# A change to a kernel

A Trainium2 kernel in raw Bass. Each change is traced through the code before it is run; then its result is given, and at the end why.

## The inputs

From the reference program:

~~~python
D_MODEL = 1024
BATCH = 1
SEQ = 256
DEPTH = 2
N_META = 16
GRID_W = 64
Q_BLOCK = 128
HEAD_DIM = 64
A_HEADS = D_MODEL // 256
A_VDIM = 2 * HEAD_DIM
B_HEADS = D_MODEL // 128
B_KV_HEADS = 2
C_HEADS = D_MODEL // 64
C_KV_HEADS = 2
WINDOW = 128
D_FF = 4 * D_MODEL
REL_BUCKETS = 32
REL_MAX_DIST = 128
REL_HEADS = A_HEADS + C_HEADS
ROPE_THETA = 10000.0
ROPE_AXIS_DIM = HEAD_DIM // 2
EPS = 1e-6
NEG_INF = -1e30
N_EVEN = (DEPTH + 1) // 2
N_ODD = DEPTH // 2
A_Q = A_HEADS * 2 * HEAD_DIM
A_K = A_HEADS * 2 * HEAD_DIM
A_V = A_HEADS * A_VDIM
B_Q = B_HEADS * HEAD_DIM
B_K = B_KV_HEADS * HEAD_DIM
B_V = B_KV_HEADS * HEAD_DIM
EVEN_SPLITS = (A_Q, A_Q + A_K, A_Q + A_K + A_V, A_Q + A_K + A_V + B_Q, A_Q + A_K + A_V + B_Q + B_K)
EVEN_IN = A_Q + A_K + A_V + B_Q + B_K + B_V
EVEN_MIX = A_HEADS * A_VDIM + B_HEADS * HEAD_DIM
C_Q = C_HEADS * HEAD_DIM
C_K = C_KV_HEADS * HEAD_DIM
ODD_SPLITS = (C_Q, C_Q + C_K)
ODD_IN = C_Q + 2 * C_K
ODD_MIX = C_HEADS * HEAD_DIM
def setup_inputs(seed=0):
    out = dict(first_inputs(seed))
    for name, value in second_inputs(seed + 1).items():
        if name != "x":
            out[name + "_2"] = value
    return out
def setup_inputs(seed=0):
    import zlib
    import numpy as np
    out = dict(_drawn_inputs(seed))
    spreads = {}
    factors = {'qk_norm': 2.93,
     'sinks': 8.0,
     'kv_norm_2': 4.58,
     'attn_norm_2': 8.0,
     'router_group_b_2': 6.098,
     'router_expert_b_2': 8.0}
    for name, (base, spread) in spreads.items():
        noise = np.random.default_rng([zlib.crc32(name.encode()), seed]).standard_normal(out[name].shape)
        drawn = base * np.exp(spread * noise) if base else spread * noise
        out[name] = __import__('jax').numpy.asarray(drawn.astype(out[name].dtype))
    for name, factor in factors.items():
        out[name] = (out[name] * factor).astype(out[name].dtype)
    return out
~~~

## The kernel

This version passes the check below. Parts that the changes do not touch are left out, as marked.

~~~python
import math
from contextlib import ExitStack
import numpy as np
import concourse.bass as bass
from concourse import mybir
F32 = mybir.dt.float32
F32R = mybir.dt.float32r
I32 = mybir.dt.int32
ALU = mybir.AluOpType
ACT = mybir.ActivationFunctionType
AX = mybir.AxisListType
P = 128
D = 1024
KC = D // P
META, REAL = 16, 256
T0 = META + REAL
EPS = 1e-6
SLOTS = 6
DENSE_SLOTS = 4
AHEAD = 3
TILE = 4096
DH = 64
A_HEADS, C_HEADS = 4, 16
BUCKETS = 32
NREL = 2 * T0 - 1
TW = 416
RET_H = 4
EXPERTS = 16
HALF = 64
OVER = 8
PAIRS = (EXPERTS + OVER) // 2
FFB = 8
NEG = -1e30
CONST = {}
# ... lines 35 to 42 left out
NCONST = _at
GAINS = ["norm_attn0", "norm_mlp0", "norm_attn1", "norm_mlp1", "norm_final", "ret_norm", "ffn0", "kv_norm",
         "attn_norm", "ffn1", "final2"]
SUBLN, QG, KG = 8 * len(GAINS), 8 * len(GAINS) + 1, 8 * len(GAINS) + 2
NGAIN = 8 * len(GAINS) + 3
IN0 = (3, 4, 0, 1, 2)
DENSE = ([("in0", j) for j in IN0] + [("out0", j) for j in range(2)]
# ... lines 50 to 57 left out
    def put(name, a):
        c[:, CONST[name][0]:CONST[name][1]] = a
# ... lines 60 to 113 left out
def program(nc, A, out, dbg=None):
    ctx = ExitStack()
    def sb(name, shape, dt=F32):
        return ctx.enter_context(nc.sbuf_tensor(name, shape, dt))
    def sem(name):
        return ctx.enter_context(nc.semaphore(name))
# ... lines 120 to 122 left out
        before = {}
# ... lines 124 to 137 left out
    def plan_quarter(name, j, q, full):
        quarter_of[name, j, q] = len(quarters)
        quarters.append((name, j, q))
        read.append(full)
    def plan_columns(name, n, by, per, j, q):
        plan_next((name, n), by, parts=per)
        for c in range(per):
            plan_quarter(TILE_NAME.get(name, name), j, q + c, uses[name, n]["full"] - per + 1 + c)
        uses[name, n]["quarter"] = len(quarters) - per
    def plan_next(key, by, n=1, parts=1):
        if turn[0] % 8 + n > 8:
            turn[0] = 0
        b = turn[0] % 8
        turn[0] += n
        plan(key, by, *range(b, b + n), parts=parts)
    def plan_norm(i):
        plan_next(("norm", i), "act")
    TILE_NAME = {"in1k": "in1", "ret_qk": "ret_in", "ret_g": "ret_in", "mk": "kv", "mq": "wq"}
# ... lines 156 to 176 left out
    def attention_steps(units, ahead):
        steps = []
        for s in range(len(units) + ahead):
            if s < len(units):
                steps.append(("scores", s))
            if s >= ahead:
                u = s - ahead
                steps.append(("turn", u))
                if u >= 1 and units[u][0] != units[u - 1][0]:
                    steps.append(("pv", units[u - 1][0]))
        steps.append(("pv", units[-1][0]))
        return steps
# ... lines 189 to 210 left out
    MLP = [dict(nu=4, nd=8, dq=2, T=T0, c0=0), dict(nu=2, nd=4, dq=1, T=REAL, c0=META)]
    def mlp_full(l, what, b, q, parts=0):
        m = MLP[l]
        per = 4 + 4 * m["dq"]
        if what == "up":
            return b * per + (m["full"] + 4 - per + q + 1)
        return b * per + (m["full"] + 8 + m["dq"] * (q + 1) - parts)
    def mlp_full_any(l, what, b, q, parts=0):
        if what == "up" and b == 0:
            return MLP[l]["full"] + q + 1
        return mlp_full(l, what, b, q, parts) - (4 if what == "down" and b == FFB - 1 else 0)
    def mlp_tiles():
        return [("up", 0)] + [x for b in range(FFB - 1) for x in (("up", b + 1), ("down", b))] + [("down", FFB - 1)]
# ... lines 224 to 270 left out
    def plan_moe(l):
# ... lines 272 to 278 left out
        plan_next(("slotw", l), "dve")
        uses["moe", l, "entry"] = dict(before={e: max(n for f, n in last_on if f == e) for e in
                                               {x[0] for x in last_on}})
        for b in range(4):
# ... lines 283 to 314 left out
    for n, key in enumerate(DENSE):
# ... lines 316 to 323 left out
        if key == ("ret_out", 3) or key == ("wo", 1):
            l = 0 if key[0] == "ret_out" else 1
            uses["moe", l, "tiles"] = list(holder)
            holder = [("moe", l)] * DENSE_SLOTS
            recent = [0, 3, 1, 2]
    PLAIN = {("in0", 2): ("va", 2), ("in0", 4): ("vb", 2), ("in1", 2): ("vc", 2),
             **{("kv", 2 + j): ("mv", j, 1) for j in range(2)}}
    def tile_free(key):
        if key in PLAIN:
            return psum_full, uses[PLAIN[key]]["full"]
        return wl_ready, quarter_of[key[0], key[1], 3] + 1
    with nc.sbuf_tensor("ring", [P, SLOTS, TILE], F32) as ring:
        pass
    sb("ring_dense", [P, DENSE_SLOTS * TILE])
    wh = sb("weight_high", [P, 4, P * KC], F32R)
    wl = sb("weight_low", [P, 4, P * KC], F32R)
# ... lines 340 to 343 left out
    SW = T0 + 1
    with nc.sbuf_tensor("ret_low", [P, 2 * KC, REAL], F32R) as yl:
        pass
    with nc.sbuf_tensor("xh_region", [P, 2 * 2 * SW + 3 * 2 * P], F32) as window:
        pass
    xh = sb("x_high", [P, KC, T0], F32R)
    with nc.sbuf_tensor("x_low", [P, KC, T0], F32R) as xl:
# ... lines 351 to 354 left out
    ARENA = 13312
    MLP_AT, GATE_AT = C_HEADS * TW + 2 * 4 * T0, 8192
    with nc.sbuf_tensor("before_hidden", [P, MLP_AT], F32):
        with nc.sbuf_tensor("hidden_high", [P, 2, 4, T0], F32R) as hh, \
             nc.sbuf_tensor("hidden_low", [P, 2, 4, T0], F32R) as hl:
            pass
    with nc.sbuf_tensor("before_gate", [P, GATE_AT], F32):
        with nc.sbuf_tensor("ret_high", [P, 2 * KC, REAL], F32R) as yh:
            pass
    EXPERT_AT = ARENA - 2048 - REAL
    with nc.sbuf_tensor("before_experts", [P, EXPERT_AT], F32):
        with nc.sbuf_tensor("results_high", [P, D], F32R) as yeh, \
             nc.sbuf_tensor("results_low", [P, D], F32R) as yel, \
             nc.sbuf_tensor("slot_token", [P, REAL], F32R) as oht:
# ... lines 369 to 371 left out
    def const(name, *dims):
        a = cst[:, CONST[name][0]:CONST[name][1]]
        return a.rearrange("p (a b) -> p a b", a=dims[0]) if dims else a
    def slot(s, k=8):
        return ring[:, s, :].rearrange("p (k n) -> p k n", k=k)
    pos = [0]
    def area(n, *dims, at=None):
# ... lines 379 to 391 left out
    def tiny(n, *dims):
        a = spos[0]
        spos[0] += n
        assert spos[0] <= 448
        v = small[:, a:a + n]
        if len(dims) == 2:
            v = v.rearrange("p (a b) -> p a b", a=dims[0])
        if len(dims) == 3:
            v = v.rearrange("p (a b c) -> p a b c", a=dims[0], b=dims[1])
        return v
# ... lines 402 to 409 left out
    S = sq[:, :, :].rearrange("p a b -> p (a b)")[:, 0:6 * SW].rearrange("p (u m w) -> p u m w", u=3, m=2)
# ... lines 411 to 488 left out
    router = sb("router", [P, 2, 180])
    rw = [router[:, l, 0:160].rearrange("p (k n) -> p k n", k=8) for l in range(2)]
    rbias = [router[:, l, 160:180] for l in range(2)]
    sinks = tiny(16)
    lamv = tiny(4 * 64, 4, 64)
    lamt = tiny(2 * 64, 2, 64)
    lam2 = tiny(2)
    neg_lam = tiny(1)
    nm = tiny(4, 2, 2)
    nms = tiny(4, 2, 2)
    rsum = tiny(4, 2, 2)
    rinv = tiny(4, 2, 2)
    ratio = tiny(1)
    warm = tiny(1)
    psum = ctx.enter_context(nc.psum_tensor("psum", [P, 8, 512], F32))
    def query_column(q):
        return T0 - 1 + q
    def keys_of(tile_, at):
        return tile_[..., at - T0 + 1:at + 1][..., ::-1]
    psum_full, act_drained, dve_drained = sem("psum_full"), sem("act_drained"), sem("dve_drained")
    drained = {"act": act_drained, "dve": dve_drained}
    w_full = [sem(f"w_full{s}") for s in range(DENSE_SLOTS)]
    x_loaded, const_loaded, small_loaded = sem("x_loaded"), sem("const_loaded"), sem("small_loaded")
    oneh_loaded, tables_loaded, gains_loaded = sem("oneh_loaded"), sem("tables_loaded"), sem("gains_loaded")
    relrow_ready, relrow_saved, bias_a_loaded, bias_c_loaded = (sem("relrow_ready"), sem("relrow_saved"),
                                                               sem("bias_a_loaded"), sem("bias_c_loaded"))
    sq_ready, xn_ready, h_normed = sem("sq_ready"), sem("xn_ready"), sem("h_normed")
    dve_chain, act_chain = sem("dve_chain"), sem("act_chain")
    headsq_ready, qk_normed, rope_done = sem("headsq_ready"), sem("qk_normed"), sem("rope_done")
    lam_exp, lam_prod, eps_set, zero_col = sem("lam_exp"), sem("lam_prod"), sem("eps_set"), sem("zero_col")
    max_ready, exp_done, probs_ready = sem("max_ready"), sem("exp_done"), sem("probs_ready")
    biasm_ready, scored = sem("biasm_ready"), sem("scored")
    subsq_ready, sub_done = sem("subsq_ready"), sem("sub_done")
    hid_ready, hh_ready, hl_ready = sem("hid_ready"), sem("hh_ready"), sem("hl_ready")
    wh_ready, wl_ready = sem("wh_ready"), sem("wl_ready")
    xh_ready, xl_ready = sem("xh_ready"), sem("xl_ready")
    ret_rot, ret_sT, ret_osq, ret_y = sem("ret_rot"), sem("ret_sT"), sem("ret_osq"), sem("ret_y")
    xq_ready = sem("xq_ready")
    mmax, mexp, mprob = sem("mmax"), sem("mexp"), sem("mprob")
    gexp_in, gexp, eexp_in, eexp = sem("gexp_in"), sem("gexp"), sem("eexp_in"), sem("eexp")
    sel_ready, route_ready = sem("sel_ready"), sem("route_ready")
    rows_in, slotw_in = sem("rows_in"), sem("slotw_in")
    moe = [dict((n, sem(f"moe{l}_{n}")) for n in
                ("pe", "onehot", "xe_act", "xe_dve", "oht", "silu", "hidden", "turned", "y_high", "y_low", "zeroed",
                 "chain"))
           for l in range(2)]
    moe_w = [[sem(f"moe{l}_w{s}") for s in range(SLOTS)] for l in range(2)]
    out_ready, out_saved = sem("out_ready"), sem("out_saved")
    def from_use(name, per):
        return lambda c: (dve_drained, uses[name, c // per]["drained"])
    def from_mlp(l):
        m = MLP[l]
        per = KC // m["nd"]
        return lambda c: (dve_drained, m["dve"] + m["nd"] * (FFB - 1) + c // per + 1)
    def from_moe(l):
        return lambda c: (dve_drained, uses["moe_acc", l, c // 2]["drained"])
    NORMS = [
        (0, T0, 0, lambda c: (x_loaded, 16)), (0, T0, 1, from_use("out0", 1)), (0, T0, 2, from_mlp(0)),
        (META, REAL, 3, from_use("out1", 2)), (META, REAL, 4, from_mlp(1)),
        (META, REAL, 5, lambda c: (h_normed, 8)), (META, REAL, 6, lambda c: (dve_drained, uses["ret_out", 4 + c // 2]["drained"])),
        (META, REAL, 7, from_moe(0)), None, (META, REAL, 9, from_use("wo", 2)), (META, REAL, 10, from_moe(1)),
    ]
    sq_base, xn_base, a, b = {}, {}, 0, 0
    for i, n in enumerate(NORMS):
        if n is None:
            continue
        sq_base[i], xn_base[i] = a, b
        a += 8
        if i not in (4, 10):
            b += 8
    SPLITS = ["norm0", "att0", "norm1", "norm2", "att1", "norm3", "norm5", "ret", "norm7", "xq", "moba"]
    split_base, a = {}, 0
    for name in SPLITS:
        split_base[name] = a
        a += 16 if name == "ret" else 8
    def quarter_view(key, q):
        name, j = key
        if name == "ret_in" and 4 <= j < 8:
            return slot(tile[key]["slot"])[:, 2 * q:2 * q + 2, :]
        down = name.startswith("mlp") and (j == 2 * FFB - 1 or (j > 0 and j % 2 == 0))
        k = 4 if down else 8
        return slot(tile[key]["slot"], k)[:, :, TILE // k // 4 * q:TILE // k // 4 * (q + 1)]
    def split_view(w, key, c):
        k = quarter_view(key, 0).shape[1]
        return w[:, c % 4, :].rearrange("p (k n) -> p k n", k=k)
    def quarters_of(key):
        if key[0] == "ret_v":
            return 4
        return 2 if key[0] in ("in1", "out1", "ret_qk", "ret_g", "ret_out", "mk", "mq", "wo") else 1
    def mlp_read(l, x, i):
        m = MLP[l]
        return i * (8 + 8 * m["dq"]) + (read[m["quarter"] + x + 16] - (8 + 8 * m["dq"]))
    block = ctx.enter_context(nc.Block())
    @block.sync
    def _(sp):
        def load(key, pairs=None):
            t = tile[key]
            if t["after"] is not None:
                if t["after"][0] == "moe":
                    sp.wait_ge(moe[t["after"][1]]["pe"], pairs * 6 + pe_read[t["slot"] % 3])
                else:
                    sp.wait_ge(*tile_free(t["after"]))
            sp.dma_start(ring[:, t["slot"], :], A["w_dense"][t["n"], :, :]).then_inc(w_full[t["slot"]], 16)
        def load_mlp(l):
            name = f"mlp{l}"
            for j in range(4):
                load((name, j))
            first = tile[name, 0]["n"]
            with sp.Fori(1, FFB // 2) as i:
                for j in range(4):
                    sp.wait_ge(wl_ready, i * 16 + (MLP[l]["quarter"] + 4 * j + 4 - 16))
                    sp.dma_start(ring[:, mlp_slots[name][j], :],
                                 A["w_dense"][bass.ds(i * 4 + (first + j), 1), :, :].rearrange("a p n -> p (a n)")
                                 ).then_inc(w_full[mlp_slots[name][j]], 16)
        def load_experts(l):
            held = uses["moe", l, "tiles"]
            def take_slot(s):
                sp.wait_ge(*(tile_free(held[s]) if s < DENSE_SLOTS else (psum_full, read[segment_end[l] - 1])))
            def load_pair(wait, row):
                for w in range(3):
                    for x in range(2):
                        s = 3 * x + w
                        wait(s)
                        sp.dma_start(ring[:, s, :],
                                     A["w_expert"][l, bass.ds(row(x) + w, 1), :, :].rearrange("a p n -> p (a n)")
                                     ).then_inc(moe_w[l][s], 16)
            for w in range(3):
                for x in range(2):
                    take_slot(3 * x + w)
                    sp.dma_start(ring[:, 3 * x + w, :], A["w_expert"][l, 3 * x + w, :, :]).then_inc(
                        moe_w[l][3 * x + w], 16)
            def taken(p):
                return lambda s: sp.wait_ge(moe[l]["pe"], p * 6 + pe_read[s % 3])
            with sp.Fori(1, EXPERTS // 2 - 1) as p:
                load_pair(taken(p), lambda x: p * 6 + 3 * x)
            sp.wait_ge(route_ready, l + 1)
            pairs = sp.value_load(pairs_i[0:1, 0:1], min_val=EXPERTS // 2, max_val=PAIRS)
            with sp.Fori(EXPERTS // 2 - 1, pairs) as p:
                e = [sp.value_load(expert_i[0:1, bass.ds(p * 2 + (x - EXPERTS + 2), 1)], min_val=0, max_val=EXPERTS - 1)
                     for x in range(2)]
                load_pair(taken(p), lambda x: e[x] * 3)
            return pairs
        pe_read = {0: 6 - 6, 1: 7 - 6, 2: 11 - 6}
        pairs = None
        sp.dma_start(hT[:, :, :], A["x"][:, :, :]).then_inc(x_loaded, 16)
        sp.dma_start(cst[:, 0:2 * P], A["constants"][:, 0:2 * P]).then_inc(const_loaded, 16)
        sp.dma_start(gain[:, :], A["gains"][:, :]).then_inc(gains_loaded, 16)
        sp.dma_start(onehot_table, A["rel_table"][:, :]).then_inc(oneh_loaded, 16)
        sp.dma_start(onehot[:, 0:NREL], A["onehot"][:, :]).then_inc(oneh_loaded, 16)
        for key in DENSE:
            if key == ("in0", IN0[2]):
                sp.dma_start(cst[:, 2 * P:], A["constants"][:, 2 * P:]).then_inc(tables_loaded, 16)
            if key[0].startswith("mlp"):
                if key[1] == 0:
                    load_mlp(int(key[0][-1]))
                continue
            load(key, pairs)
            if key == ("ret_out", 3):
                pairs = load_experts(0)
        load_experts(1)
        for c in range(KC):
            sp.wait_ge(out_ready, c + 1)
            sp.dma_start(out[c * P:(c + 1) * P, :], xn[:, c, META:T0]).then_inc(out_saved, 16)
        sp.wait_ge(out_saved, 16 * KC)
    @block.gpsimd
    def _(pool):
        pool.wait_ge(relrow_ready, 1)
        pool.dma_start(A["scratch"][:, :], relrow[:, 0:NREL]).then_inc(relrow_saved, 16)
        pool.wait_ge(relrow_saved, 16)
        src = bass.AP(A["scratch"].tensor, 0, [[1, P], [NREL, A_HEADS], [1, TW]])
        pool.dma_start(bias_a, src).then_inc(bias_a_loaded, 16)
        def squares(l):
            m = MLP[l]
            cols = slice(0, m["T"])
            per = 4 // m["nu"]
            before = FFB * MLP[0]["nu"] if l else 0
            def square(b, n, first=False):
                pool.wait_ge(act_drained, b * m["nu"] + (m["act"] + n + 1))
                if not first:
                    pool.wait_ge(hl_ready, b * m["nu"] + (before - m["nu"] + n + 1))
                pieces = slice(per * n, per * (n + 1))
                pool.tensor_tensor(hid[:, pieces, cols], relu[:, pieces, cols], relu[:, pieces, cols],
                                   ALU.mult).then_inc(hid_ready, 1)
# ... lines 672 to 677 left out
        pool.wait_ge(dve_drained, uses["out0", 7]["drained"])
        src = bass.AP(A["scratch"].tensor, A_HEADS * NREL, [[1, P], [NREL, C_HEADS], [1, TW]])
        pool.dma_start(bias_c, src).then_inc(bias_c_loaded, 16)
        pool.wait_ge(bias_c_loaded, 16)
# ... lines 682 to 693 left out
    def _(pe):
        def take(key):
            for e, n in uses[key]["before"].items():
                pe.wait_ge(drained[e], n)
            return psum[:, uses[key]["banks"][0], :] if len(uses[key].get("banks", [0])) == 1 else None
        def got(key):
            pe.wait_ge(drained[uses[key]["by"]], uses[key]["drained"])
        def weights(key):
            t = tile[key]
            pe.wait_ge(w_full[t["slot"]], 16 * t["load"])
            return slot(t["slot"])
        def three(o, c, k, cols, high, low, start, stop):
            pe.matmul(o, wl[:, c % 4, cols], high, start=start, stop=False)
            pe.matmul(o, wh[:, c % 4, cols], low, start=False, stop=False)
            return pe.matmul(o, wh[:, c % 4, cols], high, start=False, stop=stop)
        def columns(key, high, low, T, split=None):
            o = take(key)
            c0 = uses[key]["quarter"]
            per = 2 if T == REAL else 1
            for c in range(per):
                pe.wait_ge(wl_ready, c0 + c + 1)
                for k in range(KC):
                    if split is not None and c == 0:
                        pe.wait_ge(xl_ready, split_base[split] + (k + 1))
                    mm = three(o[:, c * T:(c + 1) * T], c0 + c, k, slice(k * P, (k + 1) * P), high[:, k, :],
                               low[:, k, :], k == 0, k == KC - 1)
                mm.then_inc(psum_full, 1)
        def rows(key, w, first, n, x, a, b):
            o = take(key)
            for k in range(KC):
                mm = pe.matmul(o[0:b - a, 0:n], x[:, k, a:b], w[:, k, first:first + n],
                               start=(k == 0), stop=(k == KC - 1))
            mm.then_inc(psum_full, 1)
        def norm(i):
            c0, T, _, _ = NORMS[i]
            o = take(("norm", i))
            for c in range(KC):
                pe.wait_ge(sq_ready, sq_base[i] + c + 1)
                mm = pe.matmul(o[:, 0:T], const("ones"), xn[:, c, c0:c0 + T], start=(c == 0), stop=(c == KC - 1))
            mm.then_inc(psum_full, 1)
        KT = [(0, P), (P, 2 * P), (2 * P, T0)]
        QT = [(META, META + P), (META + P, T0), (0, META)]
# ... lines 736 to 768 left out
        def attention(name, units, q, k, v, diag, pT, qcols, keys, T, merged, base):
            for what, s in attention_steps(units, 2):
# ... lines 771 to 788 left out
                else:
# ... lines 790 to 792 left out
                    for kt, (ka, kb) in enumerate(KT):
                        for m in range(1 if merged(s) else 2):
                            rows_ = slice(0, P) if merged(s) else slice(64 * m, 64 * m + 64)
                            mm = pe.matmul(psum[rows_, 6 + s % 2, 0:T], v(s, kt, m)[0:kb - ka, :],
                                           pT[0:kb - ka, s % 2, kt, m, 0:T], start=(kt == 0), stop=(kt == 2))
# ... lines 798 to 814 left out
        def mlp(l):
# ... lines 816 to 823 left out
            def up(b, c, parity, first=False, second=False):
                for q in range(4):
# ... lines 826 to 830 left out
                    for k in range(KC):
                        if first and q == 0:
                            pe.wait_ge(xl_ready, split_base[split] + (k + 1))
                        mm = three(o, c + q, k, slice(k * P, (k + 1) * P), xh[:, k, c0:T0], xl[:, k, c0:T0],
                                   k == 0, k == KC - 1)
                    mm.then_inc(psum_full, 1)
            def down(b, c, parity, first=False):
                for n in range(nd):
# ... lines 839 to 843 left out
                    for x in range(per):
                        o = psum[:, 4 + n % 4, x * T:(x + 1) * T]
                        for k in range(4):
                            if n == 0 and x == 0 and (k * nu) % 4 == 0:
                                pe.wait_ge(hl_ready, b * nu + (hbase + k * nu // 4 + 1))
                            a = 256 * k + P * ((n * per + x) % 2)
                            mm = three(o, c + q, k, slice(a, a + P), hh[:, parity, k, 0:T],
                                       hl[:, parity, k, 0:T], k == 0, k == 3)
                    mm.then_inc(psum_full, 1)
# ... lines 853 to 894 left out
        for j in range(4):
            take(("ret_v", j))
            b0, c0 = uses["ret_v", j]["banks"][0], uses["ret_v", j]["quarter"]
            for q in range(4):
                pe.wait_ge(wl_ready, c0 + q + 1)
                for half in range(2):
                    k = 2 * q + half
                    w = slice(512 * half, 512 * half + 512)
                    for tt in range(2):
                        o, t = psum[:, b0 + tt, :], slice(META + tt * P, META + (tt + 1) * P)
                        pe.matmul(o, xl[:, k, t], wh[:, (c0 + q) % 4, w], start=(k == 0), stop=False)
                        pe.matmul(o, xh[:, k, t], wl[:, (c0 + q) % 4, w], start=False, stop=False)
# ... lines 907 to 938 left out
        for n in range(8):
            half = slice(8 * (n // 4), 8 * (n // 4) + 8)
            o = take(("ret_out", n))
            c0 = uses["ret_out", n]["quarter"]
            for c in range(2):
                pe.wait_ge(wl_ready, c0 + c + 1)
                for k in range(KC):
                    if n % 4 == 0 and c == 0 and k % 4 == 0:
                        pe.wait_ge(xl_ready, split_base["ret"] + 8 * (n // 4) + k + 4)
                    mm = three(o[:, c * REAL:(c + 1) * REAL], c0 + c, k, slice(k * P, (k + 1) * P), yh[:, half, :][:, k, :],
                               yl[:, half, :][:, k, :], k == 0, k == KC - 1)
                mm.then_inc(psum_full, 1)
        def experts(l):
            M = moe[l]
# ... lines 953 to 975 left out
                                      const("ident"))
                mm.then_inc(psum_full, 1)
            o = take(("rows", l))
            pe.wait_ge(rows_in, l + 1)
            pe.matmul(o, const("ones"), dg[:, :, :, :].rearrange("p a b q -> p (a b q)"), start=True,
                      stop=True).then_inc(psum_full, 1)
            o = take(("slotw", l))
            pe.wait_ge(slotw_in, l + 1)
            for tt in range(2):
                for kk in range(2):
                    mm = pe.matmul(o[:, 0:PAIRS], mdoh[:, 2 * tt + kk, :], cw[:, tt, kk, :],
                                   start=(tt + kk == 0), stop=(tt + kk == 2))
            mm.then_inc(psum_full, 1)
            for e, n in uses["moe", l, "entry"]["before"].items():
                pe.wait_ge(drained[e], n)
            pe.wait_ge(M["zeroed"], 1)
            for b in range(4):
                pe.matmul(psum[:, 4 + b, :], yeh[:, 0:P], yeh[:, 0:512], start=True, stop=True).then_inc(M["pe"], 1)
            pe.wait_ge(route_ready, l + 1)
            pairs = pe.value_load(pairs_i[0:1, 0:1], min_val=EXPERTS // 2, max_val=PAIRS)
            def scatter(done):
                for c in range(KC):
                    for high, part in enumerate((yel, yeh)):
                        mm = pe.matmul(psum[:, 4 + c // 2, REAL * (c % 2):REAL * (c % 2) + REAL],
                                       part[:, c * P:(c + 1) * P], oht[:, :], start=False, stop=done and high == 1,
                                       skip_group_check=True)
                    if done and c % 2:
                        mm.then_inc(psum_full, 1)
                return mm
            def gather():
                for c in range(KC):
                    for tt in range(2):
                        mm = pe.matmul(psum[:, c // 4, P * (c % 4):P * (c % 4) + P], xnat[:, tt, c * P:(c + 1) * P],
                                       oh[:, tt, :], start=(tt == 0), stop=(tt == 1))
                mm.then_inc(M["pe"], 1)
            def both(w, bank, x_, k, cols, start, stop):
                for x in range(2):
                    mm = pe.matmul(psum[HALF * x:HALF * x + HALF, bank, :], x_[:, k, HALF * x:HALF * x + HALF],
                                   w[x][:, k, cols], start=start, stop=stop)
                return mm
            pe.wait_ge(M["onehot"], 1)
            got(("nat", l, 3))
            gather()
            with pe.Fori(0, pairs) as p:
                pe.wait_ge(M["xe_act"], p + 1)
                pe.wait_ge(M["xe_dve"], p + 1)
                for g in range(2):
                    for x in range(2):
                        pe.wait_ge(moe_w[l][3 * x + g], p * 16 + 16)
                    for k in range(KC):
                        mm = both([slot(g), slot(3 + g)], g, xe, k, slice(0, 512), k == 0, k == KC - 1)
                    mm.then_inc(M["pe"], 1)
                pe.wait_ge(M["y_low"], p + 1)
                pe.wait_ge(M["oht"], p + 1)
                scatter(False).then_inc(M["pe"], 1)
                pe.wait_ge(M["hidden"], p + 1)
                for f in range(4):
                    mm = pe.transpose(psum[:, 2, f * P:(f + 1) * P], hs[:, f * P:(f + 1) * P], const("ident"))
                mm.then_inc(M["pe"], 1)
                pe.wait_ge(M["onehot"], p + 2)
                gather()
                pe.wait_ge(M["turned"], p + 1)
                for x in range(2):
                    pe.wait_ge(moe_w[l][3 * x + 2], p * 16 + 16)
                for f in range(4):
                    for half in range(2):
                        mm = both([slot(2, 4), slot(5, 4)], 2 + half, hmid, f, slice(512 * half, 512 * half + 512),
                                  f == 0, f == 3)
                mm.then_inc(M["pe"], 1)
            pe.wait_ge(M["y_low"], pairs + 1)
            pe.wait_ge(M["oht"], pairs + 1)
            scatter(True)
        experts(0)
        norm(7)
        def turned(name, n, raw):
            o = take((name + "rot", n))
            got((name, n))
            pe.matmul(o, const("rotm"), raw, start=True, stop=True).then_inc(psum_full, 1)
        for n in range(4):
            columns(("mk", n), xhr, xlr, REAL, "norm7" if n == 0 else None)
            if n >= 1:
                turned("mk", n - 1, mtmp[:, (n - 1) % 2, :])
        turned("mk", 3, mtmp[:, 1, :])
        for j in range(2):
            w = weights(("kv", 2 + j))
            for tt in range(2):
                rows(("mv", j, tt), w, 0, 512, xn, META + tt * P, META + (tt + 1) * P)
        for n in range(4):
            columns(("mq", n), xhr, xlr, REAL, "xq" if n == 0 else None)
            if n >= 1:
                turned("mq", n - 1, mtmp[:, (n - 1) % 2, :])
        turned("mq", 3, mtmp[:, 1, :])
        pe.wait_ge(rope_done, 6 + 8)
        got(("mv", 1, 1))
        for h in range(8 + 3):
            if h < 8:
                o = take(("mscore", h))
                pe.matmul(o[:, 0:P], mq[:, h, 0:P], mk[:, h, 0:P], start=True, stop=True)
                pe.matmul(o[:, P:384], mq[:, h, P:REAL], mk[:, h, :], start=True, stop=True).then_inc(psum_full, 1)
            if 2 <= h < 10:
                g = h - 2
                o = take(("mturn", g))
                pe.wait_ge(mprob, g + 1)
                for a, t in ((0, 0), (P, 1), (REAL, 1)):
                    mm = pe.matmul(o[:, a:a + P], mS[:, g % 3, a:a + P], mdiag[:, g % 3, t, :], start=True, stop=True)
                mm.then_inc(psum_full, 1)
            if h >= 3:
                g = h - 3
                o = take(("mpv", g))
                got(("mturn", g))
                pe.matmul(o[:, 0:REAL], mv[:, 0, g * P:g * P + P], mpT[:, g % 2, 0:REAL], start=True, stop=True)
                pe.matmul(o[:, P:REAL], mv[:, 1, g * P:g * P + P], mpT[:, g % 2, REAL:384], start=False, stop=True,
                          skip_group_check=True).then_inc(psum_full, 1)
# ... lines 1089 to 1093 left out
    def _(act):
        chain = [0]
        def link(ins):
            chain[0] += 1
            ins.then_inc(act_chain, 1)
            act.wait_ge(act_chain, chain[0])
        def full(key):
            act.wait_ge(psum_full, uses[key]["full"])
            b = uses[key]["banks"]
            return psum[:, b[0], :] if len(b) == 1 else psum[:, b[0]:b[0] + 2, :]
        def drain(key, dst, src, func=ACT.Copy, **kw):
            full(key)
            act.activation(dst, src(full(key)) if callable(src) else src, func, **kw).then_inc(act_drained, 1)
# ... lines 1107 to 1110 left out
        def split_weights(upto, last_down=None):
            while done[0] < min(upto, segment_end[segment[0]]):
                c = done[0]
                name, j, q = quarters[c]
                t = tile[name, j]
                act.wait_ge(w_full[t["slot"]], 16 * t["load"])
                if c >= 4:
                    act.wait_ge(psum_full, read[c - 4])
                if c == segment_end[0]:
                    act.wait_ge(moe[0]["pe"], last_down)
                act.activation(split_view(wh, (name, j), c), quarter_view((name, j), q), ACT.Copy).then_inc(wh_ready, 1)
                done[0] += 1
        def stay_ahead(key):
            split_weights(uses[key]["quarter"] + quarters_of(key) + AHEAD)
        def split_input(name, pieces, src, dst, ready):
            for c in range(pieces):
                w = ready(c)
                if w is not None:
                    act.wait_ge(*w)
                act.activation(dst[:, c, :], src[:, c, :], ACT.Copy).then_inc(xh_ready, 1)
# ... lines 1131 to 1149 left out
        KT = [(0, P), (P, 2 * P), (2 * P, T0)]
# ... lines 1151 to 1167 left out
        def attention(name, units, pT, qcols, ctx_out, merged, direct, base):
            for s in range(len(units) + 1):
                if s < len(units):
                    j, t = units[s]
                    n = qcols[t][1] - qcols[t][0]
                    W = T0 if name == "att0" else SW
# ... lines 1174 to 1185 left out
                if s >= 1:
# ... lines 1187 to 1191 left out
                    M = 1 if merged(j) else 2
# ... lines 1193 to 1200 left out
        QT = [(META, META + P), (META + P, T0), (0, META)]
# ... lines 1202 to 1215 left out
        def mlp(l):
# ... lines 1217 to 1221 left out
            def split(x, i):
                key = (name, x // 4)
                act.wait_ge(w_full[tile[key]["slot"]], i * 16 + 16 * tile[key]["load"])
                act.wait_ge(psum_full, mlp_read(l, x - 4, i))
                act.activation(split_view(wh, key, m["quarter"] + x), quarter_view(key, x % 4),
                               ACT.Copy).then_inc(wh_ready, 1)
            def relu_piece(b, q, parity, first=False):
                if q % pieces != pieces - 1:
                    return
                n = q // pieces
                act.wait_ge(psum_full, m["full"] + q + 1 if first else mlp_full(l, "up", b, q))
                if not first:
                    act.wait_ge(hid_ready, b * nu + (hbase + n + 1 - nu))
                bk = n if nu == 4 else 2 * parity + n
                act.activation(relu[:, pieces * n:pieces * (n + 1), 0:T],
                               psum[:, bk, 0:pieces * T].rearrange("p (c t) -> p c t", c=pieces),
                               ACT.Relu).then_inc(act_drained, 1)
            def high(b, n, parity, first=False):
                if n >= nu:
                    return
                act.wait_ge(hid_ready, b * nu + (hbase + n + 1))
                if not first:
                    act.wait_ge(psum_full, mlp_full(l, "down", b - 2, 3))
                piece = slice(pieces * n, pieces * (n + 1))
                act.activation(hh[:, parity, piece, 0:T], hid[:, piece, 0:T], ACT.Copy).then_inc(hh_ready, 1)
            def step(b, parity, ahead, first=False):
                for q in range(4):
                    ahead(q)
                    relu_piece(b + 1, q, 1 - parity)
                for q in range(4):
                    ahead(4 + q)
                    high(b + 1, q, 1 - parity, first)
            def static(b):
                return lambda q: split_weights(m["quarter"] + 4 + 8 * b + q + 1 + AHEAD)
# ... lines 1256 to 1297 left out
        def gated(g):
            act.wait_ge(ret_y, g + 1)
            for c in range(4 * g, 4 * g + 4):
                act.activation(yh[:, c, :], ro[:, c, :], ACT.Copy).then_inc(xh_ready, 1)
# ... lines 1302 to 1319 left out
        def experts(l):
            M = moe[l]
# ... lines 1322 to 1330 left out
            def gathered(value):
                act.wait_ge(M["pe"], value)
                act.activation(xe[:, 0:4, :], psum[:, 0, :].rearrange("p (c s) -> p c s", c=4),
                               ACT.Copy).then_inc(M["xe_act"], 1)
# ... lines 1335 to 1384 left out
    def _(v):
        chain = [0]
        def link(ins):
            chain[0] += 1
            ins.then_inc(dve_chain, 1)
            v.wait_ge(dve_chain, chain[0])
        def full(key):
            v.wait_ge(psum_full, uses[key]["full"])
            b = uses[key]["banks"]
            return psum[:, b[0], :] if len(b) == 1 else psum[:, b[0]:b[0] + 2, :]
        def drained_by_act(key):
            v.wait_ge(act_drained, uses[key]["drained"])
        done, segment = [0], [0]
        def split_weights(upto):
            while done[0] < min(upto, segment_end[segment[0]]):
                c = done[0]
                name, j, q = quarters[c]
                v.wait_ge(wh_ready, c + 1)
                v.tensor_tensor(split_view(wl, (name, j), c), quarter_view((name, j), q),
                                split_view(wh, (name, j), c).bitcast(F32), ALU.subtract).then_inc(wl_ready, 1)
                done[0] += 1
        def stay_ahead(key):
            split_weights(uses[key]["quarter"] + quarters_of(key) + AHEAD)
        def low(name, c, src, high, dst):
            v.wait_ge(xh_ready, split_base[name] + c + 1)
            v.tensor_tensor(dst[:, c, :], src[:, c, :], high[:, c, :].bitcast(F32), ALU.subtract).then_inc(xl_ready, 1)
# ... lines 1411 to 1433 left out
        H = A_HEADS + C_HEADS
# ... lines 1435 to 1476 left out
        def attention(name, units, diag, qcols, bias, merged, direct, base):
            W = T0 if name == "att0" else SW
# ... lines 1479 to 1516 left out
        QT = [(META, META + P), (META + P, T0), (0, META)]
        def bias0(s, j, t):
            n = QT[t][1] - QT[t][0]
            return keys_of(bias_a[0:n, j, :], query_column(QT[t][0])).unsqueeze(1).to_broadcast([n, 2, T0])
# ... lines 1521 to 1528 left out
        def residual(key, c, per, T, c0):
            o = full(key)
            v.tensor_tensor(hT[:, c:c + per, c0:T0], hT[:, c:c + per, c0:T0],
                            o[:, 0:per * T].rearrange("p (c t) -> p c t", c=per), ALU.add).then_inc(dve_drained, 1)
# ... lines 1533 to 1537 left out
        def mlp(l):
# ... lines 1539 to 1543 left out
            def split(x, i):
                key = (name, x // 4)
                c = m["quarter"] + x
                v.wait_ge(wh_ready, i * 16 + (c + 1))
                v.tensor_tensor(split_view(wl, key, c), quarter_view(key, x % 4), split_view(wh, key, c).bitcast(F32),
                                ALU.subtract).then_inc(wl_ready, 1)
            def low_hidden(b, n, parity):
                if n >= nu:
                    return
                v.wait_ge(hh_ready, b * nu + (hbase + n + 1))
                piece = slice(n * 4 // nu, (n + 1) * 4 // nu)
                v.tensor_tensor(hl[:, parity, piece, 0:T], hid[:, piece, 0:T], hh[:, parity, piece, 0:T].bitcast(F32),
                                ALU.subtract).then_inc(hl_ready, 1)
            def sums(b, q, last=False):
                for x in range(dq):
                    n = dq * q + x
                    v.wait_ge(psum_full, mlp_full_any(l, "down", b, q, dq - 1 - x) if last
                              else mlp_full(l, "down", b, q, dq - 1 - x))
                    v.wait_ge(dve_drained, b * nd + (m["dve"] + n - nd + 1))
                    h = hT[:, pieces * n:pieces * (n + 1), c0:T0]
                    v.tensor_tensor(h, h, psum[:, 4 + n % 4, 0:pieces * T].rearrange("p (c t) -> p c t", c=pieces),
                                    ALU.add).then_inc(dve_drained, 1)
            def step(b, parity, ahead):
                for q in range(4):
                    ahead(q)
                for q in range(4):
                    ahead(4 + q)
                    low_hidden(b + 1, q, 1 - parity)
                    sums(b, q)
            def static(b):
                return lambda q: split_weights(m["quarter"] + 4 + 8 * b + q + 1 + AHEAD)
# ... lines 1575 to 1599 left out
        def bias1(s, j, t):
            v.wait_ge(biasm_ready, 2 * s + 2)
            return biasm[:, s % 2, :, :]
# ... lines 1603 to 1653 left out
        def experts(l):
            M = moe[l]
# ... lines 1656 to 1667 left out
            def wide(a, n=4):
                return a.unsqueeze(2).to_broadcast([P, 2, n])
            prio = const("prio").unsqueeze(1).to_broadcast([P, 2, 4])
            def first_max(onehot_, x, m, tmp, top):
                link(v.tensor_reduce(m, x, AX.X, ALU.max))
                link(v.tensor_tensor(tmp, x, wide(m), ALU.is_equal))
                link(v.tensor_tensor(tmp, tmp, prio, ALU.mult))
                link(v.tensor_reduce(top, tmp, AX.X, ALU.max))
                link(v.tensor_tensor(onehot_, tmp, wide(top), ALU.is_equal))
# ... lines 1677 to 1713 left out
            def flat(a):
                return a.rearrange("p a b -> p (a b)")
            def compare(at):
                return v.tensor_tensor(eq4, iota, flat(at).unsqueeze(2).to_broadcast([P, 4, P]), ALU.is_equal)
            def one_hots(at):
                by_k = eq4.rearrange("p (t k) s -> p t k s", t=2)
                v.tensor_tensor(oh, by_k[:, :, 0, :], by_k[:, :, 1, :], ALU.add).then_inc(M["onehot"], 1)
                return v.tensor_scalar(gpw, at, -float(P), None, ALU.add)
# ... lines 1722 to 1762 left out
            def gathered():
                v.tensor_copy(xe[:, 4:8, :], psum[:, 1, :].rearrange("p (c s) -> p c s", c=4)).then_inc(M["xe_dve"], 1)
            def loop_link(ins, p, n):
                ins.then_inc(M["chain"], 1)
                v.wait_ge(M["chain"], p * 4 + (n + 1))
# ... lines 1768 to 1771 left out
            with v.Fori(0, pairs) as p:
                v.tensor_copy(wcur, swt[:, bass.ds(p, 1)])
                v.wait_ge(M["silu"], p + 1)
                v.wait_ge(M["pe"], p * 6 + 7)
# ... lines 1776 to 1814 left out
        def weigh(h):
            v.wait_ge(mexp, h + 1)
            link(v.reciprocal(rinv[:, h % 2, :], rsum[:, h % 2, :]))
            v.tensor_tensor(mdiag[:, h % 3, :, :], const("ident").unsqueeze(1).to_broadcast([P, 2, P]),
                            rinv[:, h % 2, :].unsqueeze(2).to_broadcast([P, 2, P]), ALU.mult).then_inc(mprob, 1)
# ... lines 1820 to 1839 left out
def _tiles(w):
    K, N = w.shape
    n = -(-N // 512)
    if N % 512:
        w = np.concatenate([w, np.zeros((K, n * 512 - N), w.dtype)], 1)
    return w.reshape(K // D, KC, P, n, 512).transpose(0, 3, 2, 1, 4).reshape(-1, P, TILE)
def _flat(w):
    return w.reshape(4, P, D).transpose(1, 0, 2).reshape(P, TILE)
def _features(v):
    return v.reshape(KC, P).T
def kernel(**inputs):
# ... lines 1851 to 1854 left out
    def mlp(l):
        up = _tiles(a["w_up"][l])
        down = [_flat(a["w_down"][l][512 * j:512 * j + 512])[None] for j in range(FFB)]
        dense.append(up[0:1])
        for j in range(FFB - 1):
            dense.append(up[j + 1:j + 2])
            dense.append(down[j])
        dense.append(down[-1])
# ... lines 1863 to 1867 left out
    L = 2
    gate = a["expert_w_gate_2"].reshape(L, EXPERTS, KC, P, 512).transpose(0, 1, 3, 2, 4).reshape(L, EXPERTS, 1, P, TILE)
    up = a["expert_w_up_2"].reshape(L, EXPERTS, KC, P, 512).transpose(0, 1, 3, 2, 4).reshape(L, EXPERTS, 1, P, TILE)
    down = a["expert_w_down_2"].reshape(L, EXPERTS, 4, P, D).transpose(0, 1, 3, 2, 4).reshape(L, EXPERTS, 1, P, TILE)
    gains = [a["norm_attn"][0], a["norm_mlp"][0], a["norm_attn"][1], a["norm_mlp"][1], a["norm_final"],
             a["ret_norm_2"][0], a["ffn_norm_2"][0], a["kv_norm_2"], a["attn_norm_2"][0], a["ffn_norm_2"][1],
# ... lines 1874 to 1879 left out
    arrays = {
        "x": np.concatenate([a["meta_tokens"], a["x"][0]], 0).T.reshape(KC, P, T0).transpose(1, 0, 2),
        "w_dense": np.concatenate(dense, 0),
        "w_expert": np.concatenate([gate, up, down], 2).reshape(L, 3 * EXPERTS, P, TILE),
        "gains": np.concatenate([_features(g) for g in gains]
                                + [a["diff_subln"][0][:, None], np.concatenate([qk[0], qk[0]])[:, None],
# ... lines 1886 to 1895 left out
    A, maps = {}, {}
    for name, v in arrays.items():
        v = np.ascontiguousarray(v)
        maps[name + "_dram"] = v
        A[name] = nc.dram_tensor(name + "_dram", v.shape, mybir.dt.from_np(v.dtype), kind="ExternalInput").ap()
    A["scratch"] = nc.dram_tensor("scratch_dram", (A_HEADS + C_HEADS, NREL), F32, kind="Internal").ap()
    out = nc.dram_tensor("out_dram", (D, REAL), F32, kind="ExternalOutput").ap()
# ... lines 1903 to 1906 left out
~~~

## The check

Each version is built for the chip and then run in the instruction-level simulator with its race detector on. The run must end, and the outputs must be finite and agree with the reference within bounds. A version can fail by a data race, a semaphore race, a deadlock, NaN or inf, wrong values, a read of memory that it has not written, or a refusal by the build. The simulator fills memory that was never written with NaN and refuses most reads of bytes that still belong to an earlier tile.

## Change 1, to the kernel above

~~~diff
--- before.py
+++ after.py
@@ -533,6 +533,7 @@
                  "chain"))
            for l in range(2)]
     moe_w = [[sem(f"moe{l}_w{s}") for s in range(SLOTS)] for l in range(2)]
+    moe_rest = [[sem(f"moe{l}_rest{s}") for s in range(SLOTS)] for l in range(2)]
     out_ready, out_saved = sem("out_ready"), sem("out_saved")
     def from_use(name, per):
         return lambda c: (dve_drained, uses[name, c // per]["drained"])
@@ -609,14 +610,16 @@
                     for x in range(2):
                         s = 3 * x + w
                         wait(s)
-                        sp.dma_start(ring[:, s, :],
-                                     A["w_expert"][l, bass.ds(row(x) + w, 1), :, :].rearrange("a p n -> p (a n)")
-                                     ).then_inc(moe_w[l][s], 16)
+                        for landed, half in ((moe_w, slice(0, TILE // 2)), (moe_rest, slice(TILE // 2, TILE))):
+                            sp.dma_start(ring[:, s, half],
+                                         A["w_expert"][l, bass.ds(row(x) + w, 1), :, half].rearrange("a p n -> p (a n)")
+                                         ).then_inc(landed[l][s], 16)
             for w in range(3):
                 for x in range(2):
                     take_slot(3 * x + w)
-                    sp.dma_start(ring[:, 3 * x + w, :], A["w_expert"][l, 3 * x + w, :, :]).then_inc(
-                        moe_w[l][3 * x + w], 16)
+                    for landed, half in ((moe_w, slice(0, TILE // 2)), (moe_rest, slice(TILE // 2, TILE))):
+                        sp.dma_start(ring[:, 3 * x + w, half], A["w_expert"][l, 3 * x + w, :, half]).then_inc(
+                            landed[l][3 * x + w], 16)
             def taken(p):
                 return lambda s: sp.wait_ge(moe[l]["pe"], p * 6 + pe_read[s % 3])
             with sp.Fori(1, EXPERTS // 2 - 1) as p:
@@ -1020,9 +1023,10 @@
                 pe.wait_ge(M["xe_act"], p + 1)
                 pe.wait_ge(M["xe_dve"], p + 1)
                 for g in range(2):
-                    for x in range(2):
-                        pe.wait_ge(moe_w[l][3 * x + g], p * 16 + 16)
                     for k in range(KC):
+                        if k % 4 == 0:
+                            for x in range(2):
+                                pe.wait_ge((moe_rest if k else moe_w)[l][3 * x + g], p * 16 + 16)
                         mm = both([slot(g), slot(3 + g)], g, xe, k, slice(0, 512), k == 0, k == KC - 1)
                     mm.then_inc(M["pe"], 1)
                 pe.wait_ge(M["y_low"], p + 1)
@@ -1035,9 +1039,10 @@
                 pe.wait_ge(M["onehot"], p + 2)
                 gather()
                 pe.wait_ge(M["turned"], p + 1)
-                for x in range(2):
-                    pe.wait_ge(moe_w[l][3 * x + 2], p * 16 + 16)
                 for f in range(4):
+                    if f % 2 == 0:
+                        for x in range(2):
+                            pe.wait_ge((moe_rest if f else moe_w)[l][3 * x + 2], p * 16 + 16)
                     for half in range(2):
                         mm = both([slot(2, 4), slot(5, 4)], 2 + half, hmid, f, slice(512 * half, 512 * half + 512),
                                   f == 0, f == 3)
~~~

### Trace

1. The diff, in order.
 - Hunk 1 adds `moe_rest`: 2 layers × 6 slots, so 12 semaphores named `moe{l}_rest{s}`.
 - Hunk 2, `load_pair`: each load of ring slot `s` becomes two loads, columns 0..2047 counted on `moe_w[l][s]` and columns 2048..4095 on `moe_rest[l][s]`.
 - Hunk 2, preload: the same split, behind the same `take_slot(3 * x + w)`.
 - Hunk 3, gate and up matmuls: the wait before the `k` loop moves inside it, at k=0 on `moe_w` and at k=4 on `moe_rest`.
 - Hunk 4, down matmuls: waits at f=0 on `moe_w` and at f=2 on `moe_rest`.

2. Do the 12 semaphores fit? The printed declarations give 3 for PSUM and drains, 4 `w_full`, then singles up to `slotw_in` for 59 in all, 24 for `moe`, 12 for `moe_w` and 2 for the output: 97. With 12 more the printed total is 109. The Trainium skill's overview gives 256 per NeuronCore. The names are distinct by l and s, and none repeats `moe{l}_w{s}`. Some lines are left out, and of the 256 on the core some are reserved, but the remainder is ample.

3. Does column 2048 fall where the matmuls switch waits? For gate and up, `slot(g)` rearranges 4096 as k=8 by n=512, so k=0..3 cover columns 0..2047 and k=4..7 cover 2048..4095. `if k % 4 == 0` fires at k=0 and k=4, and `moe_rest if k else moe_w` picks `moe_w` at 0 and `moe_rest` at 4. For down, `slot(2, 4)` is k=4 by n=1024: f=0,1 cover 0..2047 and f=2,3 cover 2048..4095. `f % 2 == 0` fires at 0 and 2, with `moe_rest` at 2. `half` only slices 512 columns inside one f, so it never crosses the boundary. In DRAM, gate and up are transposed to P, KC, 512 and down to P, 4, D, each then flattened to P, TILE, so the same column order is loaded. Every column is covered by the wait preceding its read.

4. Which slots does each wait name? With g=0 the operands are slots 0 and 3, and the waits name `3 * x + g` = 0 and 3. With g=1 both sides are 1 and 4. For down, `slot(2, 4)` and `slot(5, 4)` meet `3 * x + 2` = 2 and 5. Both x are waited for before the pair of matmuls in `both`.

5. Do the counts stay exact? The preload gives each of the twelve semaphores of one layer 16. PE at p=0 waits for `p * 16 + 16` = 16. `Fori(1, EXPERTS // 2 - 1)` runs p=1..6 and adds 16 to each per trip, so p=3 waits for 64 after four loads. The second loop runs p=7..pairs-1, with pairs from 8 to 12; at p=11 the wait is 192 and the twelfth load supplies it. Layer 1 uses `moe_rest[1]`, which starts at zero.

6. Could two transfers in flight fill one semaphore together? The DMA page warns that a shared semaphore may reach a count by early completions of a later DMA. Here the halves have separate semaphores, so one half cannot vouch for the other. For slot 0, load p is issued only after `moe[l]["pe"]` reaches `p * 6 + 0`. PE's count stands at 5 before the loop (four zeroing matmuls plus a gather), and the trip's increments are gate, up, scatter, transposes, gather, down. Gate in trip p-1 makes it 5 + 6(p-1) + 1 = 6p. That increment rides on k=7's matmul, which follows both waits in program order, so load p-1 of both halves had fully landed. For w=1 the value is 6p+1, up; for w=2 it is 6p+5, down: 5 + 6(p-1) + 6. One load per semaphore is outstanding at most.

7. Can the second half overwrite bytes still being read? Both halves follow the single `wait(s)`, and the wait is on the last matmul of that slot's use. The tensor engine page states that matmuls start and complete in program order, so k=0..6 are done when k=7 increments. Preload: both halves follow `take_slot`, which was already there for the whole slot, so the second half is guarded by the same condition, including slots 4 and 5, which lie over `wh` and `wl`: `ring_dense` is 4 slots of 16 KiB, then each of those is 4 × 1024 × 4 bytes, 16 KiB.

8. Does anything after the experts depend on the old meaning of `moe_w`, now only half a slot? Dense loads with `t["after"][0] == "moe"` wait for `pairs * 6 + pe_read[slot % 3]`, the last trip's read of that slot. PE reached it only past the `moe_rest` waits, so the last second half has landed before the slot is overwritten. ACT's first split after the experts waits for `moe[0]["pe"]` at `last_down`, likewise. The printed users of `moe_w` are only SP and PE. Parts of `experts` on other engines are left out and are not guessed at; the printed parts there read `psum` and `xe`, not the ring.

9. Are the new DMA operands legal? `A["w_expert"][l, bass.ds(...), :, half]` has shape [1, 128, 2048]; `a p n -> p (a n)` merges a dimension of size 1, giving [128, 2048] against `ring[:, s, half]`, also [128, 2048]. Each partition is one run of 8192 bytes. The slowest dimension is 128 on both sides, so 16 engines each have about 8 partitions, far under 65,535 descriptors. In the preload the source is [128, 2048] as well. `row(x) + w` is now used twice, unaltered between uses; `landed` and `half` are consumed at once, with no late closure.

10. Can the moved waits make a cycle? SP issues the halves back to back with nothing between. At trip p PE waits for down's second half; SP issued it after `6p+5`, which trip p-1's down produced. Gate's loads come earlier in SP's order and need only 6p. PE never waits for a load that needs a later PE increment. A wait inside an accumulation group leaves start and stop flags alone: `k == 0`, `k == KC - 1` unchanged, with no other PE matmul slipped between.

11. Weighing: the riskiest new access is the read of columns 2048..4095 at k=4 and f=2; it is closed by `pe.wait_ge((moe_rest if k else moe_w)[l][3 * x + g], p * 16 + 16)` and its down counterpart. No fault is found in the printed lines, and the remainder of doubt is in how the builder lowers twice as many register-addressed DMAs. The forecast is that the version passes.

Verdict before the run: it passes the check (chance of passing: 94 in 100).

### Result

The version passed the check. It also gave the right result on a Trainium2 chip.

## Why change 1 passed

A near version failed with a semaphore race:

~~~text
SemaphoreRace: PE (I-7080) waits for semaphore $183 moe0_w0 >= 16, which can be met by SP (I-229) (incremented it to 16) and also by SP (I-230) (incremented it to 32): on hardware the wait may pass after either.
~~~

From that version to this one:

~~~diff
--- before.py
+++ after.py
@@ -534,4 +534,5 @@
            for l in range(2)]
     moe_w = [[sem(f"moe{l}_w{s}") for s in range(SLOTS)] for l in range(2)]
+    moe_rest = [[sem(f"moe{l}_rest{s}") for s in range(SLOTS)] for l in range(2)]
     out_ready, out_saved = sem("out_ready"), sem("out_saved")
     def from_use(name, per):
@@ -610,14 +611,14 @@
                         s = 3 * x + w
                         wait(s)
-                        for half in (slice(0, TILE // 2), slice(TILE // 2, TILE)):
+                        for landed, half in ((moe_w, slice(0, TILE // 2)), (moe_rest, slice(TILE // 2, TILE))):
                             sp.dma_start(ring[:, s, half],
                                          A["w_expert"][l, bass.ds(row(x) + w, 1), :, half].rearrange("a p n -> p (a n)")
-                                         ).then_inc(moe_w[l][s], 16)
+                                         ).then_inc(landed[l][s], 16)
             for w in range(3):
                 for x in range(2):
                     take_slot(3 * x + w)
-                    for half in (slice(0, TILE // 2), slice(TILE // 2, TILE)):
+                    for landed, half in ((moe_w, slice(0, TILE // 2)), (moe_rest, slice(TILE // 2, TILE))):
                         sp.dma_start(ring[:, 3 * x + w, half], A["w_expert"][l, 3 * x + w, :, half]).then_inc(
-                            moe_w[l][3 * x + w], 16)
+                            landed[l][3 * x + w], 16)
             def taken(p):
                 return lambda s: sp.wait_ge(moe[l]["pe"], p * 6 + pe_read[s % 3])
@@ -1026,5 +1027,5 @@
                         if k % 4 == 0:
                             for x in range(2):
-                                pe.wait_ge(moe_w[l][3 * x + g], p * 32 + (16 + 4 * k))
+                                pe.wait_ge((moe_rest if k else moe_w)[l][3 * x + g], p * 16 + 16)
                         mm = both([slot(g), slot(3 + g)], g, xe, k, slice(0, 512), k == 0, k == KC - 1)
                     mm.then_inc(M["pe"], 1)
@@ -1042,5 +1043,5 @@
                     if f % 2 == 0:
                         for x in range(2):
-                            pe.wait_ge(moe_w[l][3 * x + 2], p * 32 + (16 + 8 * f))
+                            pe.wait_ge((moe_rest if f else moe_w)[l][3 * x + 2], p * 16 + 16)
                     for half in range(2):
                         mm = both([slot(2, 4), slot(5, 4)], 2 + half, hmid, f, slice(512 * half, 512 * half + 512),
~~~

It could most easily have broken at completion counting. A slot's two half loads are issued back to back with no wait between them, so they are in flight together. Had both incremented one semaphore, a count of 16 would not say which half had landed.

The near version did that: both halves used `.then_inc(moe_w[l][s], 16)`, and the first gate wait was `p * 32 + (16 + 4 * k)`, 16 at p=0, k=0. The message reports that PE's wait for `moe0_w0 >= 16` can be met by I-229 (to 16) and also by I-230 (to 32). These are likely the two preload halves of slot 0; the message names no source line.

The deciding rule is in the DMA skill page: up to 16 engines finish independently, so two DMAs in flight should not share a semaphore when a wait counts only one of them. The message applies it as a wait that two increments can meet.

Here `landed` alternates `moe_w` and `moe_rest`, so 16 on either means that exact half. The switch falls on the column boundary: k=4 × 512 and f=2 × 1024 are both 2048. Successive loads stay apart through `wait(s)`: slot 0 needs `pe` ≥ 6p, which gate of trip p-1 raises (5 + 6(p-1) + 1) after both its waits. A chip run of the near version: not run.

The trace in hindsight. The forecast was right, by the real cause. Step 6 decided it: "the halves have separate semaphores, so one half cannot vouch for the other". Its counts recompute: 6p, 6p+1 and 6p+5. Step 3's boundary at 2048, step 5's 64 at p=3 and 192 at p=11, and step 2's 97 and 109 also hold.

One side remark is false. Step 8: "the printed parts there read `psum` and `xe`": the `gathered` functions read `psum` and write `xe`, and DVE's printed parts also read `eq4`, `swt` and others. None reads the ring, so the finding stands.

Step 8's "likewise" for `last_down` rested on a left-out value. The passing run settles step 11's doubt about lowering the doubled register-addressed loads.

To carry over. When one load is split into halves that are in flight together, check that each half has its own semaphore if a wait counts only one of them, that each wait falls on the split's column boundary, and that the slot is refilled only after reads that followed both waits.
